# A change to a kernel

A Trainium2 kernel in raw Bass. Each change is traced through the code before it is run; then its result is given, and at the end why.

## The inputs

From the reference program:

~~~python
D_MODEL = 1024
BATCH = 1
SEQ = 512
DEPTH = 1
CTX_LEN = 256
GRID_W = 64
RET_HEADS = 8
RET_DK = 64
RET_DV = 64
QK_WIDTH = RET_HEADS * RET_DK
RET_WIDTH = RET_HEADS * RET_DV
RET_CHUNK = 128
ROPE_PAIRS_PER_AXIS = RET_DK // 4
ROPE_BASE = 10000.0
FNET_GROUPS = 4
FNET_GROUP_DIM = 128
FNET_WIDTH = FNET_GROUPS * FNET_GROUP_DIM
MIX_WIDTH = RET_WIDTH + FNET_WIDTH
Q_OFF = 0
K_OFF = Q_OFF + QK_WIDTH
V_OFF = K_OFF + QK_WIDTH
G_OFF = V_OFF + RET_WIDTH
F_OFF = G_OFF + RET_WIDTH
IN_WIDTH = F_OFF + FNET_WIDTH
PEER_HEADS = 8
PEER_D_KEY = 256
PEER_N_KEYS = 128
PEER_N_EXPERTS = PEER_N_KEYS * PEER_N_KEYS
PEER_TOPK = 16
PEER_BLOCK = 128
N_MOD = 6
EPS = 1e-6
kernel_name = 'hybrid_retention_fnet_peer_dit_layer'
_drawn_inputs = setup_inputs
def setup_inputs(seed: int = 0) -> dict:
    key = jax.random.key(seed)
    ks = jax.random.split(key, 24)
    f32 = jnp.float32
    def nrm(k, shape, scale):
        return jax.random.normal(k, shape, f32) * scale
    def gain(k, shape):
        return 1.0 + 0.05 * jax.random.normal(k, shape, f32)
    base_decay = -(5.0 + jnp.arange(RET_HEADS, dtype=f32)) * np.float32(np.log(2.0))
    return {
        'x': nrm(ks[0], (BATCH, SEQ, D_MODEL), 1.0),
        'c': nrm(ks[1], (BATCH, D_MODEL), 1.0),
        'ctx': nrm(ks[2], (BATCH, CTX_LEN, D_MODEL), 1.0),
        'c_ctx': nrm(ks[3], (D_MODEL,), 1.0),
        'w_ada': nrm(ks[4], (DEPTH, D_MODEL, N_MOD * D_MODEL), 0.5 * D_MODEL ** -0.5),
        'b_ada': nrm(ks[5], (DEPTH, N_MOD * D_MODEL), 0.01),
        'norm_pre_mix': gain(ks[6], (DEPTH, D_MODEL)),
        'norm_post_mix': gain(ks[7], (DEPTH, D_MODEL)),
        'w_in': nrm(ks[8], (DEPTH, D_MODEL, IN_WIDTH), D_MODEL ** -0.5),
        'ret_decay_fwd': base_decay[None, :] + nrm(ks[9], (DEPTH, RET_HEADS), 0.05),
        'ret_decay_bwd': base_decay[None, :] + nrm(ks[10], (DEPTH, RET_HEADS), 0.05),
        'ret_norm_gain': gain(ks[11], (DEPTH, RET_WIDTH)),
        'w_out': nrm(ks[12], (DEPTH, MIX_WIDTH, D_MODEL), MIX_WIDTH ** -0.5),
        'norm_pre_ffn': gain(ks[13], (DEPTH, D_MODEL)),
        'norm_post_ffn': gain(ks[14], (DEPTH, D_MODEL)),
        'peer_w_query': nrm(ks[15], (DEPTH, D_MODEL, PEER_HEADS * PEER_D_KEY), D_MODEL ** -0.5),
        'peer_sub_keys_1': nrm(ks[16], (DEPTH, PEER_N_KEYS, PEER_D_KEY // 2), (PEER_D_KEY // 2) ** -0.5),
        'peer_sub_keys_2': nrm(ks[17], (DEPTH, PEER_N_KEYS, PEER_D_KEY // 2), (PEER_D_KEY // 2) ** -0.5),
        'peer_u': nrm(ks[18], (DEPTH, PEER_N_EXPERTS, D_MODEL), D_MODEL ** -0.5),
        'peer_v': nrm(ks[19], (DEPTH, PEER_N_EXPERTS, D_MODEL), D_MODEL ** -0.5),
    }
def setup_inputs(seed=0):
    import zlib
    import numpy as np
    out = dict(_drawn_inputs(seed))
    spreads = {}
    factors = {'norm_post_ffn': 3.984}
    for name, (base, spread) in spreads.items():
        noise = np.random.default_rng([zlib.crc32(name.encode()), seed]).standard_normal(out[name].shape)
        drawn = base * np.exp(spread * noise) if base else spread * noise
        out[name] = jnp.asarray(drawn.astype(out[name].dtype))
    for name, factor in factors.items():
        out[name] = (out[name] * factor).astype(out[name].dtype)
    return out
~~~

## The kernel

This version passes the check below. Parts that the changes do not touch are left out, as marked.

~~~python
from contextlib import ExitStack
import math
import numpy as np
import concourse.bass as bass
from concourse import mybir
F32 = mybir.dt.float32
F32R = mybir.dt.float32r
U32 = mybir.dt.uint32
F16 = mybir.dt.float16
ALU = mybir.AluOpType
ACT = mybir.ActivationFunctionType
AX = mybir.AxisListType.X
P = 128
D = 1024
KC = D // P
N = 512
TB = N // P
NCTX = 256
CB = NCTX // P
GRID_W = 64
# ... lines 21 to 26 left out
PH = 8
TOPK = 16
CAND = 64
PICKS = PH * TOPK
KEYS = 128
EB = 128
# ... lines 33 to 36 left out
OUT_UNITS = ((0, 2), (0, 3), (1, 2), (1, 3), (0, 0), (0, 1), (1, 0), (1, 1))
Q_BANKS = (0, 1)
ND = 384
TD = ND // P
TOP_ORDER = (3, 0, 1, 2)
# ... lines 42 to 49 stand in the diff
CHUNK_STEPS = CHUNK // TOK_STEP
CHUNKS = ND // CHUNK
GRP = 8
GROUPS_V = EB // GRP
BUFS = 2
# ... lines 55 to 89 stand in the diff
def plan_units():
    units = []
    for piece in (1, 2, 4, 0, 3):
        units += [("in", piece * W512, j) for j in range(4)]
    units += [("out", half * W512, j) for half, j in OUT_UNITS]
    units += [("q", c * P, 0) for c in range(2 * PH)]
    return units
def build(nc, x, ctxt, cols, w_ada, w_in, w_out, w_q, keys, u_t, u_nat, v_nat, rope, dft, dft_small, ident_in,
# ... lines 98 to 101 left out
    with es:
        def sem(name):
            return es.enter_context(nc.semaphore(name))
        base = 16896
        K = 1024
        rA = base
        rC = rA + 32 * K
        rH = rC + 16 * K
        rD = rH + 8 * K
        rE = rD + 16 * K
        rJ = rE + 32 * K
# ... lines 113 to 118 left out
        def at(name, offset, shape, dt=F32):
            return nc.alloc_sbuf_tensor_at(name, [P] + shape, dt, offset=offset)
# ... lines 121 to 128 left out
        dft_hi = at("dft_hi", rA, [2 * TB, N], F32R)
# ... lines 130 to 136 left out
        dft_raw = at("dft_raw", rC, [2 * TB, N])
# ... lines 138 to 141 left out
        part_acc = [at(f"part_acc{g}", (rH if g < 2 else rF) + 4 * K * (g % 2), [D]) for g in range(4)]
        diag = at("diag", rG + 8 * K, [2, D])
        xT = at("xT", rA + 16 * K, [KC, N])
        cxT = at("cxT", rB + 8 * K, [KC, NCTX])
        gate = at("gate", rH, [TB, W512])
        gg_both = at("gg_both", rB + 8 * K, [2, D])
        gg_last = at("gg_last", rH + 4 * K, [D])
# ... lines 149 to 156 stand in the diff
        y_lo = at("y_lo", rE + 8 * K, [2, 2, N], F32R)
        scores = at("scores", rE, [HEADS, N])
        picks = at("picks", rE + 16 * K, [3, TB, PICKS])
        onehot = at("onehot", rE + 16 * K, [2, 3, TOK_STEP, P], F16)
        one_plain = at("one_plain", rE + 28 * K, [2, TOK_STEP, P], F16)
        rope_tmp = at("rope_tmp", rJ, [2, 2, W512])
        cx = at("cx", rJ + 8 * K, [CB, D])
        four_hi = at("four_hi", rJ, [GROUPS, N], F32R)
        four_lo = at("four_lo", rJ + 8 * K, [GROUPS, N], F32R)
        q_t = at("q_t", rJ, [2, N])
        w_f32 = at("w_f32", rJ + 4 * K, [ND])
        picks_h = at("picks_h", rJ + 6 * K, [4, ND, 2], F16)
# ... lines 169 to 176 stand in the diff
        cv_sb = at("cv_sb", rG + 8 * K, [CB, W512])
        ck_sb = at("ck_sb", rG + 12 * K, [CB, W512])
# ... lines 179 to 199 left out
        grp_g = at("grp_g", rF, [BUFS, GRP, ND])
        grp_w = at("grp_w", rF + 24 * K, [BUFS, CHUNKS, GRP, CHUNK])
# ... lines 202 to 208 left out
        ones = small("ones", [P])
# ... lines 210 to 238 left out
        sp_w = small("sp_w", [PICKS])
        sp_act = small("sp_act", [PICKS])
        sp_coef = small("sp_coef", [PICKS])
# ... lines 242 to 245 left out
        ps = es.enter_context(nc.psum_tensor("ps", [P, 8, 512], F32))
        y_banks = ps[:].rearrange("p (t h) n -> p t (h n)", h=2)
        wide = y_banks[:, TB - 1, :]
        eq = ps[:, 2:6, :].rearrange("p b n -> p (b n)").rearrange("p (h k a) -> p h k a", h=PH, k=TOPK)
        cols_in, ident_ld, x_in, cx_in = sem("cols_in"), sem("ident_ld"), sem("x_in"), sem("cx_in")
        rope_in, tail_in, dft_in, x_again = sem("rope_in"), sem("tail_in"), sem("dft_in"), sem("x_again")
# ... lines 252 to 254 left out
        ada_used, split_hi, split_lo, split_used = (
            sem("ada_used"), sem("split_hi"), sem("split_lo"), sem("split_used"))
        iotas, silu_done, lg_step = sem("iotas"), sem("silu_done"), sem("lg_step")
        ada_done, rows_out, modc_done, part_done = sem("ada_done"), sem("rows_out"), sem("modc_done"), sem("part_done")
        mod2_sum, mod2_step, diag_done, gg_sum = sem("mod2_sum"), sem("mod2_step"), sem("diag_done"), sem("gg_sum")
# ... lines 260 to 265 left out
        proj_taken, f_rest, rope_step = sem("proj_taken"), sem("f_rest"), sem("rope_step")
        dft_r, dft_l = sem("dft_r"), sem("dft_l")
# ... lines 268 to 286 left out
        ptr_done, ptr_taken = sem("ptr_done"), sem("ptr_taken")
        blk_in = [sem(f"blk_in{i}") for i in range(U_RING)]
        u_hi, act_done, gelu_done = sem("u_hi"), sem("act_done"), sem("gelu_done")
# ... lines 290 to 296 stand in the diff
        cur_done, oh_done, w_mm, w_evac = sem("cur_done"), sem("oh_done"), sem("w_mm"), sem("w_evac")
        w_stored = [sem("w_stored0"), sem("w_stored1")]
        v_hi, v_lo, coef_done, coef_r, coef_l, v_mm = (
            sem("v_hi"), sem("v_lo"), sem("coef_done"), sem("coef_r"), sem("coef_l"), sem("v_mm"))
        grp_in = [sem(f"grp_in{i}") for i in range(BUFS)]
# ... lines 302 to 322 left out
        n_proj = 5
# ... lines 324 to 326 left out
        parts = 4 * KC
# ... lines 328 to 334 left out
        def _(sp):
# ... lines 336 to 349 left out
            for kc in range(KC):
                sp.dma_start(ada_w[kc][:], w_ada[kc * P:(kc + 1) * P, 0:2 * D]).then_inc(ada_in[kc], 16)
            for n in range(n_units):
                if n == 8:
                    sp.dma_start(dft_raw[:], dft).then_inc(dft_in, 16)
# ... lines 355 to 363 left out
            def load_u(b):
                if b >= U_RING:
                    sp.wait_ge(u_lo, b - U_RING + 1)
                sp.dma_start(blk_raw[b % U_RING][:], u_t[b:b + 1, :, :].rearrange("a p n -> p (a n)"),
                             ).then_inc(blk_in[b % U_RING], 16)
            def store_w(chunk, piece):
                e = EB // CHUNK_STEPS
                dst = w_dram[chunk:chunk + 1, :, :].rearrange("a p n -> p (a n)")
                sp.dma_start(dst[:, piece * (e * CHUNK):(piece + 1) * (e * CHUNK)],
                             w_stage[:, chunk % 2, piece * e:(piece + 1) * e, :].rearrange("p b t -> p (b t)"),
                             ).then_inc(w_stored[chunk % 2], 16)
            def load_v(b):
                if b >= U_RING:
                    sp.wait_ge(v_lo, b - U_RING + 1)
                else:
                    sp.wait_ge(u_lo, EB - U_RING + b + 1)
                sp.dma_start(blk_raw[b % U_RING][:], v_nat[b * P:(b + 1) * P, :]).then_inc(blk_in[b % U_RING], 16)
# ... lines 381 to 388 left out
            for b in range(EB):
                if b + U_RING < EB:
                    load_u(b + U_RING)
# ... lines 392 to 398 stand in the diff
                        store_w(stored // CHUNK_STEPS, stored % CHUNK_STEPS)
                        stored += 1
            assert stored == CHUNKS * CHUNK_STEPS
            for half in range(2):
                sp.wait_ge(w_stored[half], 16 * CHUNK_STEPS * (CHUNKS // 2))
# ... lines 404 to 412 left out
        def _(pool):
            pool.iota(iota_b[:], [[1, P]], base=0, channel_multiplier=0,
                      allow_small_or_imprecise_dtypes=True).then_inc(iotas, 1)
            pool.iota(iota_k[:], [[1, TOPK]], base=0, channel_multiplier=0,
                      allow_small_or_imprecise_dtypes=True).then_inc(iotas, 1)
            pool.iota(ck_pos[:, 0, :], [[-P, CB]], base=NCTX - 1, channel_multiplier=-1,
                      allow_small_or_imprecise_dtypes=True).then_inc(iotas, 1)
            pool.iota(ck_pos[:, 1, :], [[P, CB]], base=0, channel_multiplier=1,
                      allow_small_or_imprecise_dtypes=True).then_inc(iotas, 1)
            pool.iota(delta[:], [[1, P]], base=0, channel_multiplier=-1,
                      allow_small_or_imprecise_dtypes=True).then_inc(iotas, 1)
            pool.iota(pos_rows[:, 0, :], [[1, P]], base=1, channel_multiplier=0,
                      allow_small_or_imprecise_dtypes=True).then_inc(iotas, 1)
            pool.iota(pos_rows[:, 1, :], [[-1, P]], base=P, channel_multiplier=0,
                      allow_small_or_imprecise_dtypes=True).then_inc(iotas, 1)
            pool.memset(ones[:], 1.0).then_inc(iotas, 1)
            pool.memset(blocks[:], 0.0).then_inc(iotas, 1)
            pool.wait_ge(iotas, 9)
            for a in range(2):
                pool.memset(blocks[64 * a:64 * a + 64, 64 * a:64 * a + 64], 1.0).then_inc(iotas, 1)
            pool.wait_ge(iotas, 11)
            pool.memset(row_start[:, 0:1], 0.0).then_inc(iotas, 1)
            for i0, i1, at0, width in ((1, 4, 16, 8), (4, 8, 40, 4), (8, 16, 56, 1)):
                pool.iota(row_start[:, i0:i1], [[width, i1 - i0]], base=at0, channel_multiplier=0,
                          allow_small_or_imprecise_dtypes=True).then_inc(iotas, 1)
            pool.iota(low_bits[:], [[0, 1]], base=15, channel_multiplier=0).then_inc(iotas, 1)
            pool.wait_ge(split_used, 16)
            pool.memset(state[0][:, 0, :, :], 0.0).then_inc(iotas, 1)
            pool.memset(state[1][:, 0, :, :], 0.0).then_inc(iotas, 1)
            def rest(b):
                pool.wait_ge(u_hi, b + 1)
# ... lines 444 to 454 stand in the diff
                rest(b)
                for k in due:
# ... lines 457 to 463 left out
            for i in (0, 2):
# ... lines 465 to 467 left out
                pool.tensor_tensor(fin[:, tb, :], fin[:, tb, :], x2_back[:, tb, :], ALU.add).then_inc(fin_done[1], 1)
        @block.scalar
        def _(act):
# ... lines 471 to 480 left out
            def squares(srcs, to, first):
                for m, (src, bank) in enumerate(srcs):
                    if first + m:
                        act.wait_ge(sq_done, first + m)
# ... lines 485 to 498 left out
            def round_full(src, dst, m):
                act.wait_ge(full_done, m + 1)
                act.activation(dst, src, ACT.Copy).then_inc(full_hi, 1)
            for kc in range(KC):
                act.wait_ge(tr_done, 2 * kc + 1)
                act.activation(xT[:, kc, :], ps[:, 4 + 2 * kc % 4, :], ACT.Copy).then_inc(xt_taken, 1)
            act.wait_ge(ada_done, 1)
            act.activation(mod_rows[0:2, 0:D], ps[0:2, 0:2, :].rearrange("p a n -> p (a n)"),
                           ACT.Copy).then_inc(rows_out, 1)
            def round_unit(n):
# ... lines 509 to 518 left out
                act.activation(ws_hi[slot(s)][:], raw[:, n % RAW, :], ACT.Copy).then_inc(split_hi, 1)
            def take_piece(p):
                act.wait_ge(split_used, 4 * p + 4)
                for tb in range(TB):
                    src = ps[:, x_banks[p][tb], :]
                    dst, f = [(k_sb[:, tb, :], ACT.Copy), (v_sb[:, tb, :], ACT.Copy), (f_hi[:, tb, :], ACT.Copy),
                              (q_sb[:, tb, :], ACT.Copy), (gate[:, tb, :], ACT.Silu)][p]
                    act.activation(dst, src, f).then_inc(proj_taken, 1)
                for cb in range(CB if p < 2 else 0):
# ... lines 528 to 537 stand in the diff
                            round_full(xT[:, kc, :], hT_hi[:, kc, :], 2 * kc)
                            round_full(cxT[:, kc, :], cT_hi[:, kc, :], 2 * kc + 1)
                if 0 < p < n_proj - 1:
                    take_piece(p - 1)
# ... lines 542 to 559 stand in the diff
            def round_y(g):
                for t in range(2):
# ... lines 562 to 564 left out
                    act.activation(y_hi[:, g % 2, t, :], ps[:, 2 * g + t, :], ACT.Copy).then_inc(y_r, 1)
            def round_four(g):
                act.wait_ge(dft2_done, g + 1)
                act.activation(four_hi[:, g, :], ps[:, 2 * g, :], ACT.Copy).then_inc(four_r, 1)
# ... lines 569 to 582 left out
            act.wait_ge(iotas, 7)
# ... lines 584 to 646 left out
            def take_q(m):
# ... lines 648 to 650 left out
                act.activation(q_t[:, m % 2, :], ps[:, Q_BANKS[m % 2], :], ACT.Copy).then_inc(q_taken, 1)
# ... lines 652 to 656 left out
            def round_u(b, used, used_value):
                act.wait_ge(blk_in[b % U_RING], 16 * (b // U_RING + 1))
                act.wait_ge(used, used_value)
                act.activation(ws_hi[b % 2][:], blk_raw[b % U_RING][:], ACT.Copy).then_inc(u_hi, 1)
            def gelu(b):
                act.wait_ge(act_done, b + 1)
                if b >= 2:
                    act.wait_ge(g_out[b % 2], 16 * (b // 2))
# ... lines 665 to 670 stand in the diff
                              g_dram[:, g * GRP * ND:(g + 1) * GRP * ND]).then_inc(grp_in[buf], 16)
                act.dma_start(grp_w[:, buf, :, :, :].rearrange("p a b t -> p a (b t)"),
                              w_dram[:, :, g * GRP * CHUNK:(g + 1) * GRP * CHUNK].rearrange("a p n -> p a n"),
                              ).then_inc(grp_in[buf], 16)
            def take_w(q):
                chunk, k = divmod(q, CHUNK_STEPS)
                if k == 0 and chunk >= 2:
                    act.wait_ge(w_stored[chunk % 2], 16 * CHUNK_STEPS * (chunk // 2))
                act.wait_ge(w_mm, q + 1)
                for r in range(2):
                    t0 = TOK_STEP * k + 4 * r
# ... lines 682 to 687 stand in the diff
            take_q(2 * PH - 1)
            for b in range(EB):
                if b + 2 < EB:
                    round_u(b + 2, act_done, b + 1)
                gelu(b)
                if b == EXP_AT:
                    act.wait_ge(top_step, search_steps)
# ... lines 695 to 721 stand in the diff
                            act.wait_ge(g_out[half], 16 * (EB // 2))
                    load_group(b // GRP + BUFS - 1)
# ... lines 724 to 726 left out
            act.wait_ge(v_lo, EB)
            for i, tb in enumerate(FIN_ORDER):
                if tb < TD:
                    act.wait_ge(v_whole, tb + 1)
                else:
                    act.wait_ge(rows_used, 2 * PICKS)
# ... lines 733 to 738 left out
        def _(dve):
            dve.wait_ge(silu_done, 1)
            steps = [0]
            def lgs(ins):
                steps[0] += 1
                ins.then_inc(lg_step, 1)
# ... lines 745 to 756 left out
            dve.wait_ge(iotas, 7)
# ... lines 758 to 871 left out
            def scan(d):
# ... lines 873 to 875 left out
                for n in range(TB):
# ... lines 877 to 883 left out
                    for a in range(2):
                        own = blocks_of(ps[:, n, :], a)
                        if n:
                            ins = dve.tensor_tensor(blocks_of(new, a), blocks_of(new, a), own, ALU.add)
                        else:
                            ins = dve.tensor_copy(blocks_of(new, a), own)
# ... lines 890 to 1048 left out
            for m in range(KC + 1):
                if m < KC:
# ... lines 1051 to 1054 left out
                    dve.tensor_scalar(full2[:, m % 2, :], ps[:, 2 + m % 4, :], mod2_a[:, m:m + 1], mod2[:, 1, m:m + 1],
                                      ALU.mult, ALU.add).then_inc(full_done, 1)
# ... lines 1057 to 1065 left out
            def step(ins, wait=True):
                n[0] += 1
                ins.then_inc(top_step, 1)
# ... lines 1069 to 1095 left out
                    rest_unit(28 + m)
                    take_pair(m - 3)
# ... lines 1098 to 1105 stand in the diff
                    best_keys((tb,), (k,), [(h, a) for h in range(PH) for a in range(2)], between)
                first, second = tv[k][:, 0, :, :], tv[k][:, 1, :, :]
                for i0, i1, at0, width in ((0, 1, 0, 16), (1, 4, 16, 8), (4, 8, 40, 4), (8, 16, 56, 1)):
                    shape = [P, PH, i1 - i0, width]
                    dst = cand[:, :, at0:at0 + (i1 - i0) * width].rearrange("p h (i j) -> p h i j", j=width)
                    step(dve.tensor_tensor(dst, first[:, :, i0:i1].unsqueeze(3).broadcast_to(shape),
                                           second[:, :, 0:width].unsqueeze(2).broadcast_to(shape), ALU.add), i0 == 8)
                top16([cand[:, h, :] for h in range(PH)], [first[:, h, :] for h in range(PH)],
                      [cp[:, h * TOPK:(h + 1) * TOPK] for h in range(PH)], PH, between)
                step(dve.tensor_scalar(cp_at[:, 0, :], cp[:], 56, 2, ALU.is_ge, ALU.mult))
                step(dve.scalar_tensor_tensor(cp_at[:, 1, :], cp[:], 40, cp_at[:, 0, :], ALU.is_ge, ALU.add))
                step(dve.scalar_tensor_tensor(cp_at[:, 2, :], cp[:], 16, cp_at[:, 1, :], ALU.is_ge, ALU.add))
                step(dve.tensor_tensor(cp_at[:, 3, :], low_bits[:].broadcast_to([P, PICKS]), cp_at[:, 2, :],
                                       ALU.logical_shift_right))
                step(dve.tensor_tensor(cp_at[:, 4, :], cp[:], cp_at[:, 3, :], ALU.bitwise_and))
                step(dve.tensor_copy(cpf[:, 0, :], cp[:]), False)
                step(dve.tensor_copy(cpf[:, 1, :], cp_at[:, 4, :]), False)
                step(dve.tensor_copy(tif[:, 1, :, :], ti[k][:, 1, :, :]), False)
                step(dve.tensor_copy(tif[:, 0, :, 0:1], ti[k][:, 0, :, 0:1]), False)
                step(dve.tensor_tensor(tif[:, 0, :, 1:TOPK], ti[k][:, 0, :, 1:TOPK], ti[k][:, 0, :, 0:TOPK - 1],
                                       ALU.subtract), False)
                step(dve.tensor_copy(sm[:, 0:PH], first[:, :, 0]))
                for half in range(2):
                    step(dve.tensor_tensor(eq.rearrange("p h k a -> p (h k) a"),
                                           cpf[:, half, :].unsqueeze(2).broadcast_to([P, PICKS, TOPK]),
                                           (iota_k if half else row_start)[:].unsqueeze(1).broadcast_to([P, PICKS, TOPK]),
                                           ALU.is_equal if half else ALU.is_ge))
                    step(dve.tensor_tensor(eq, eq, tif[:, half, :, :].unsqueeze(2).broadcast_to([P, PH, TOPK, TOPK]),
                                           ALU.mult))
                    step(dve.tensor_reduce(picks[:, half, tb, :], eq.rearrange("p h k a -> p (h k) a"), AX, ALU.add))
                    between()
                step(dve.tensor_tensor(picks[:, 2, tb, :].rearrange("p (h k) -> p h k", h=PH), first,
                                       sm[:, 0:PH].unsqueeze(2).broadcast_to([P, PH, TOPK]), ALU.subtract))
            rows_done = [0]
            def some_rows(count):
# ... lines 1141 to 1153 stand in the diff
                              ALU.add).then_inc(soft_step, 1)
            dve.wait_ge(soft_step, 1)
# ... lines 1156 to 1160 left out
            dve.tensor_copy(sp_w[:], picks[:, 2, TD, :]).then_inc(sp_w_done, 1)
            def twice(row):
                return row.unsqueeze(2).broadcast_to([P, ND, 2])
            for r in range(2):
                dve.wait_ge(ptr_done, r + 1)
                dve.tensor_copy(picks_h[:, r, :, :], twice(ps[:, 2 + r, 0:ND])).then_inc(ptr_taken, 1)
            dve.wait_ge(ptr_done, 3)
            dve.tensor_scalar(w_f32[:], ps[:, 4, 0:ND], W_SCALE, None, ALU.mult).then_inc(ptr_taken, 1)
            dve.wait_ge(ptr_taken, 3)
            dve.tensor_copy(picks_h[:, 2, :, :], twice(w_f32[:])).then_inc(ptr_taken, 1)
            dve.wait_ge(ptr_taken, 4)
            dve.tensor_tensor(picks_h[:, 3, :, :], twice(w_f32[:]), picks_h[:, 2, :, :], ALU.subtract).then_inc(ptr_taken, 1)
            dve.wait_ge(ptr_taken, 5)
# ... lines 1174 to 1177 left out
            def one_hots(q):
# ... lines 1179 to 1182 left out
                if q >= 2:
                    dve.wait_ge(w_mm, q - 1)
                    dve.wait_ge(oh_done, q - 1)
# ... lines 1186 to 1188 left out
                dve.tensor_tensor(pairs(onehot[:, p, 0, :, :]), pairs(one_plain[:, p, :, :]), over_keys(2), ALU.mult)
                dve.tensor_tensor(pairs(onehot[:, p, 1, :, :]), pairs(one_plain[:, p, :, :]), over_keys(3),
# ... lines 1191 to 1203 stand in the diff
                for _ in range(count):
                    mix_row(mixed[0])
                    mixed[0] += 1
# ... lines 1207 to 1210 left out
            for b in range(PART_A, EB):
                if b == REST_DVE:
                    dve.wait_ge(u_lo, REST_DVE)
                if b >= REST_DVE:
                    rest_u(b)
# ... lines 1216 to 1231 stand in the diff
                                  grp_g[:, buf, k, :].rearrange("p (a t) -> p a t", t=CHUNK),
                                  grp_w[:, buf, :, k, :], ALU.mult).then_inc(coef_done, 1)
            def rests(b):
                p = b % V_RING
                dve.wait_ge(v_hi, b + 1)
                dve.tensor_tensor(vs_lo[p][:], blk_raw[b % U_RING][:], vs_hi[p][:].bitcast(F32),
                                  ALU.subtract).then_inc(v_lo, 1)
                dve.wait_ge(coef_r, b + 1)
                dve.tensor_tensor(coef_lo[:, p, :], coef[:, b % 2, :], coef_hi[:, p, :].bitcast(F32),
                                  ALU.subtract).then_inc(coef_l, 1)
# ... lines 1242 to 1248 stand in the diff
                dve.wait_ge(ysq_done, TB + i + 1)
                dve.tensor_scalar(ss[:, tb:tb + 1], ss[:, tb:tb + 1], 1.0 / D, EPS, ALU.mult, ALU.add).then_inc(yms_done, 1)
# ... lines 1251 to 1255 left out
                if i % 2:
                    dve.wait_ge(y_scaled, TB + i + 1)
                    dve.tensor_tensor(fin[:, tb, :], fin[:, tb, :], x2_back[:, tb, :], ALU.add).then_inc(fin_done[0], 1)
        @block.tensor
        def _(pe):
# ... lines 1261 to 1304 left out
            def transpose_pair(m):
                if m >= 4:
                    pe.wait_ge(qk_taken, m - 3)
                for tb in range(TB):
# ... lines 1309 to 1324 stand in the diff
                if d:
                    pe.wait_ge(st_taken, 2 * TB)
                else:
                    pe.wait_ge(proj_taken, 20)
# ... lines 1329 to 1339 left out
            for p in range(n_proj):
                for j in range(4):
                    s = 4 * p + j
# ... lines 1343 to 1350 stand in the diff
                    rows_of = [(hT_hi, hT_lo, tb, x_banks[p][tb]) for tb in range(TB)]
                    rows_of += [(cT_hi, cT_lo, cb, c_banks[p][cb]) for cb in range(len(c_banks[p]))]
                    for r, (th, tl, tb, bank) in enumerate(rows_of):
                        if j == 0 and bank_free[p][r]:
# ... lines 1355 to 1360 stand in the diff
                                col = slice(tb * P, (tb + 1) * P)
                                last = split_mm(ps[:, bank, :], hi[:, kk, col], lo[:, kk, col], th[:, kc, :],
                                                tl[:, kc, :], kc == 0, kc == KC - 1)
                                continue
                            last = split_mm(ps[:, bank, :], th[:, kc, tb * P:(tb + 1) * P], tl[:, kc, tb * P:(tb + 1) * P],
                                            hi[:, kk, :], lo[:, kk, :], kc == 0, kc == KC - 1)
                    last.then_inc(split_used, 1)
            pe.wait_ge(rope_step, 5 * TB)
            pe.wait_ge(st_taken, 4 * TB)
            for m in range(4):
                transpose_pair(m)
# ... lines 1372 to 1374 left out
            def dft1(g):
                for t in range(2):
# ... lines 1377 to 1381 left out
                    else:
                        pe.wait_ge(proj_taken, 24)
# ... lines 1384 to 1459 left out
            def out_part(s, tb, start, stop):
                half, j = OUT_UNITS[s - 20]
# ... lines 1462 to 1516 left out
            def query_part(m, kc):
# ... lines 1518 to 1522 left out
                if kc == KC - 1:
                    last.then_inc(split_used, 1)
# ... lines 1525 to 1537 left out
            def products(b, p, free):
                pe.wait_ge(u_lo, b + 1)
                if free is not None:
                    pe.wait_ge(gelu_done, free)
                hi = ws_hi[p][:].rearrange("p (c n) -> p c n", c=KC)
                lo = ws_lo[p][:].rearrange("p (c n) -> p c n", c=KC)
                for kc in range(KC):
                    last = split_mm(ps[:, p, 0:ND], hi[:, kc, :], lo[:, kc, :], hT_hi[:, kc, 0:ND], hT_lo[:, kc, 0:ND],
                                    kc == 0, kc == KC - 1)
                last.then_inc(act_done, 1)
            def spread(q, p, free):
                pe.wait_ge(oh_done, q + 1)
                if free is not None:
                    pe.wait_ge(w_evac, free)
                for t in range(TOK_STEP):
                    o = ps[:, 2 + t // 4, (t % 4) * P:(t % 4 + 1) * P]
                    for r in range(2):
                        last = pe.matmul(o, onehot[:, p, 2, t, :], onehot[:, p, r, t, :], start=r == 0, stop=r == 1)
# ... lines 1556 to 1572 stand in the diff
                return j // 8 * 7 + j % 8
            for j in range(16):
                part(j, PART_A + j, q0(j), 2 * q0(j) if q0(j) else None)
            with pe.Fori(1, STEPS // 14) as i:
                for j in range(16):
                    part(j, 16 * i + (PART_A + j), 14 * i + q0(j), 28 * i + 2 * q0(j))
            for j in range(STEPS // 14 * 16, PART_END - PART_A):
                part(j, PART_A + j, q0(j), 2 * q0(j))
            with pe.Fori(PART_END // 2, EB // 2) as i:
                for p in range(2):
# ... lines 1583 to 1589 stand in the diff
                        last = split_mm(ps[:, 2 * tb + half, :], coef_hi[:, p, tok], coef_lo[:, p, tok],
                                        vs_hi[p][:, col], vs_lo[p][:, col], first, final)
                    if final:
# ... lines 1593 to 1599 stand in the diff
                mix_experts(p, p, first=p == 0)
            with pe.Fori(1, EB // V_RING - 1) as i:
                for p in range(V_RING):
                    mix_experts(V_RING * i + p, p)
            for p in range(V_RING):
                mix_experts(EB - V_RING + p, p, final=p == V_RING - 1)
def tables():
    rows = N // GRID_W
# ... lines 1608 to 1623 left out
    return rope, np.ascontiguousarray(big.astype(f)), np.ascontiguousarray(small.astype(f)), np.eye(P, dtype=f)
# ... lines 1625 to 1643 left out
def kernel(**inputs):
# ... lines 1645 to 1650 left out
    g_dram = nc.dram_tensor("g_dram", [P, EB * ND + 1024], F32).ap()
    w_dram = nc.dram_tensor("w_dram", [CHUNKS, P, EB * CHUNK], F32).ap()
# ... lines 1653 to 1656 left out
~~~

## The check

Each version is built for the chip and then run in the instruction-level simulator with its race detector on. The run must end, and the outputs must be finite and agree with the reference within bounds. A version can fail by a data race, a semaphore race, a deadlock, NaN or inf, wrong values, a read of memory that it has not written, or a refusal by the build. The simulator fills memory that was never written with NaN and refuses most reads of bytes that still belong to an earlier tile.

## Change 1, to the kernel above

~~~diff
--- before.py
+++ after.py
@@ -42,8 +42,8 @@
 FIN_ORDER = (3, 0, 1, 2)
 TOK_STEP = 8
 STEPS = ND // TOK_STEP
-PART_A = 46
-EXP_AT = PART_A - 4
+PART_A = 54
+EXP_AT = PART_A - 3
 REST_DVE = PART_A + 2
 PART_END = PART_A + STEPS // 7 * 8 + STEPS % 7
 CHUNK = 64
@@ -55,35 +55,46 @@
 U_RING = 4
 V_RING = 4
 G_RING = 6
+G_EARLY = 9
 W_SCALE = 2.0 ** 14
 def spreads_after(b):
     if not PART_A <= b < PART_END or (b - PART_A) % 8 == 7:
         return None
     return (b - PART_A) // 8 * 7 + (b - PART_A) % 8
-EARLY_BLOCKS = 2
-SEARCH_ROWS = 12
+SEARCH_ROWS = ((0,) * 12, (0,) * 12, (1,) * 12, (1, 2) * 6)
 EARLY_ROWS = 6
-MIX_FROM = 122
+FIRST_ROWS = sum(map(sum, SEARCH_ROWS)) + EARLY_ROWS
+STORED_AT = PART_END + CHUNK_STEPS
+V_ACT = 11
+MIX_V = V_ACT + 3
 def share(count, i, n):
     return (i + 1) * count // n - i * count // n
 def act_rows(b):
-    if b < PART_A:
+    if b < PART_A or PART_END <= b < STORED_AT:
         return 0
     if b < PART_END:
         return 3 if spreads_after(b) is None else 1
-    late = PICKS - EARLY_BLOCKS * SEARCH_ROWS - EARLY_ROWS - STEPS - 3 * (PART_END - PART_A - STEPS)
-    return share(late, b - PART_END, MIX_FROM - PART_END) if b < MIX_FROM else 0
+    if b >= EB:
+        return 1 if b < EB + V_ACT else 0
+    late = PICKS - V_ACT - FIRST_ROWS - STEPS - 3 * (PART_END - PART_A - STEPS)
+    return share(late, b - STORED_AT, EB - STORED_AT)
 def mix_rows(b):
-    if b < MIX_FROM or b >= 2 * EB - 4:
-        return 0
-    if b < EB:
-        return 1
-    late = PICKS - (EB - MIX_FROM)
-    return share(late, b - EB, EB - 4)
+    return share(PICKS, b - MIX_V, EB - 4 - MIX_V) if MIX_V <= b < EB - 4 else 0
+def row_slot(k):
+    return k % (G_EARLY if k < FIRST_ROWS else G_RING)
+def row_turn(k):
+    return sum(row_slot(i) == row_slot(k) for i in range(k))
+def row_behind(k):
+    return max([i for i in range(k) if row_slot(i) == row_slot(k)], default=None)
 def gathers_at():
-    used = [14 + 9 * k // 8 for k in range(EARLY_BLOCKS * SEARCH_ROWS)] + [PART_A - 3] * EARLY_ROWS
-    used += [b for b in range(PART_A, EB) for _ in range(act_rows(b))]
-    first = [used[k - G_RING] + 2 if k >= G_RING else 10 + k for k in range(PICKS)]
+    third = sum(SEARCH_ROWS[2])
+    used = [19 + 5 * k // 4 for k in range(third)] + [34 + k for k in range(sum(SEARCH_ROWS[3]))]
+    used += [PART_A - 2] * EARLY_ROWS + [b for b in range(PART_A, EB + V_ACT) for _ in range(act_rows(b))]
+    first = []
+    for k in range(PICKS):
+        due = max(14 + k, used[k] - 5)
+        behind = row_behind(k)
+        first.append(due if behind is None else max(due, used[behind] + 2))
     return [[k for k in range(PICKS) if first[k] == b] for b in range(REST_DVE)]
 C_C, C_BADA, C_NPM, C_NPF, C_POST, C_RET, C_DECP, C_DECH, C_END = 0, 16, 64, 72, 80, 96, 100, 108, 124
 ROPE_KINDS = 6
@@ -149,8 +160,8 @@
         raw = at("raw", rD, [RAW, D])
         blk_raw = [at(f"blk_raw{i}", (rD, rD + 4 * K, rC, rC + 4 * K)[i], [D]) for i in range(U_RING)]
         g_buf = at("g_buf", rD + 8 * K, [2, ND])
-        row_at = (rH, rJ, rJ + 12 * K, rD + 12 * K, rC + 8 * K, rC + 12 * K)
-        rows = [at(f"rows{i}", row_at[i], [D]) for i in range(G_RING)]
+        row_at = (rH, rJ, rJ + 12 * K, rD + 12 * K, rC + 8 * K, rC + 12 * K, rJ + 8 * K, rE + 22 * K, rE + 26 * K)
+        rows = [at(f"rows{i}", row_at[i], [D]) for i in range(G_EARLY)]
         ws_hi = [at(f"ws_hi{i}", rE + 8 * K * i, [D], F32R) for i in range(SPLIT)]
         ws_lo = [at(f"ws_lo{i}", rE + 8 * K * i + 4 * K, [D], F32R) for i in range(SPLIT)]
         y_hi = at("y_hi", rE, [2, 2, N], F32R)
@@ -169,8 +180,8 @@
         coef = at("coef", rE + 16 * K, [2, ND])
         coef_hi = at("coef_hi", rE + 19 * K, [V_RING, ND], F32R)
         coef_lo = at("coef_lo", rE + 25 * K, [V_RING, ND], F32R)
-        vs_hi = [at(f"vs_hi{i}", (rE, rE + 8 * K, rA + 16 * K, rA + 24 * K)[i], [D], F32R) for i in range(V_RING)]
-        vs_lo = [at(f"vs_lo{i}", (rE, rE + 8 * K, rA + 16 * K, rA + 24 * K)[i] + 4 * K, [D], F32R) for i in range(V_RING)]
+        vs_hi = [at(f"vs_hi{i}", (rJ + 4 * K, rE, rE + 8 * K, rA + 16 * K)[i], [D], F32R) for i in range(V_RING)]
+        vs_lo = [at(f"vs_lo{i}", (rJ + 4 * K, rE, rE + 8 * K, rA + 16 * K)[i] + 4 * K, [D], F32R) for i in range(V_RING)]
         q_sb = at("q_sb", rF, [TB, W512])
         k_sb = at("k_sb", rF + 8 * K, [TB, W512])
         v_sb = at("v_sb", rG, [TB, W512])
@@ -290,7 +301,7 @@
         u_lo = sem("u_lo")
         x2_out, x2_in, h2_done, ids_done = (
             sem("x2_out"), sem("x2_in"), sem("h2_done"), sem("ids_done"))
-        rows_in = [sem(f"rows_in{i}") for i in range(G_RING)]
+        rows_in = [sem(f"rows_in{i}") for i in range(G_EARLY)]
         rows_used, sp_w_done, sp_gelu, sp_coef_done = (
             sem("rows_used"), sem("sp_w_done"), sem("sp_gelu"), sem("sp_coef_done"))
         g_out = [sem("g_out0"), sem("g_out1")]
@@ -392,7 +403,7 @@
                 else:
                     load_v(b + U_RING - EB)
                 q = spreads_after(b)
-                for _ in range(2 if b >= PART_END else q is not None and q >= CHUNK_STEPS):
+                for _ in range(b >= PART_END or q is not None and q >= CHUNK_STEPS):
                     if stored < CHUNKS * CHUNK_STEPS:
                         if stored % CHUNK_STEPS == 0:
                             sp.wait_ge(w_evac, 2 * CHUNK_STEPS * (stored // CHUNK_STEPS + 1))
@@ -444,11 +455,11 @@
                 pool.tensor_tensor(ws_lo[b % 2][:], blk_raw[b % U_RING][:], ws_hi[b % 2][:].bitcast(F32),
                                    ALU.subtract).then_inc(u_lo, 1)
             def gather(k):
-                if k >= G_RING:
-                    pool.wait_ge(rows_used, k - G_RING + 1)
-                pool.indirect_dma_start(rows[k % G_RING][:], None, u_nat if k < PICKS else v_nat,
+                if row_behind(k) is not None:
+                    pool.wait_ge(rows_used, row_behind(k) + 1)
+                pool.indirect_dma_start(rows[row_slot(k)][:], None, u_nat if k < PICKS else v_nat,
                                         bass.IndirectOffsetOnAxis(ids[:, k % PICKS:k % PICKS + 1], 0),
-                                        ).then_inc(rows_in[k % G_RING], 16)
+                                        ).then_inc(rows_in[row_slot(k)], 16)
             begun = False
             placed = gathers_at()
             for b, due in enumerate(placed):
@@ -528,10 +539,16 @@
                     src = ps[:, c_banks[p][cb], :]
                     act.activation([ck_sb, cv_sb][p][:, cb, :], src, ACT.Copy,
                                    scale=[DH ** -0.5, 1.0][p]).then_inc(proj_taken, 1)
+            def round_dft(m):
+                act.wait_ge(split_used, 4 * (n_proj - 1) + m + 1)
+                act.activation(dft_hi[:, 2 * m:2 * m + 2, :], dft_raw[:, 2 * m:2 * m + 2, :], ACT.Copy).then_inc(dft_r, 1)
             for p in range(n_proj):
                 for j in range(4):
                     if p == n_proj - 1 and j == 2:
                         take_piece(p - 1)
+                    if p == n_proj - 1 and j == 3:
+                        act.wait_ge(dft_in, 16)
+                        round_dft(0)
                     round_unit(4 * p + j)
                     if p == 0:
                         for kc in range(2 * j, 2 * j + 2):
@@ -542,18 +559,13 @@
             def take_pair(m):
                 act.wait_ge(qk_tr, m + 1)
                 act.activation((kT if m < 4 else qT)[:, m % 4, :], ps[:, m % 4, :], ACT.Copy).then_inc(qk_taken, 1)
-            def round_dft(m):
-                act.activation(dft_hi[:, 2 * m:2 * m + 2, :], dft_raw[:, 2 * m:2 * m + 2, :], ACT.Copy).then_inc(dft_r, 1)
-            act.wait_ge(dft_in, 16)
-            act.wait_ge(split_used, 4 * n_proj)
-            round_dft(0)
+            round_dft(1)
+            round_dft(2)
             for m in range(4):
                 take_pair(m)
-            round_dft(1)
+            round_dft(3)
             for m in range(4, 8):
                 take_pair(m)
-            round_dft(2)
-            round_dft(3)
             act.wait_ge(tail_in, 32)
             act.activation(dfs_hi[:], dfs_raw[:], ACT.Copy).then_inc(dft_r, 1)
             take_piece(n_proj - 1)
@@ -665,6 +677,14 @@
                 act.activation(g_buf[:, b % 2, :], ps[:, b % 2, 0:ND], ACT.Gelu).then_inc(gelu_done, 1)
                 act.wait_ge(gelu_done, b + 1)
                 act.dma_start(g_dram[:, b * ND:(b + 1) * ND], g_buf[:, b % 2, :]).then_inc(g_out[b % 2], 16)
+            def load_first_g(piece):
+                k = slice(piece * GRP // 2, (piece + 1) * GRP // 2)
+                act.dma_start(grp_g[:, 0, k, :].rearrange("p k n -> p (k n)"),
+                              g_dram[:, k.start * ND:k.stop * ND]).then_inc(grp_in[0], 16)
+            def load_first_w(piece):
+                a = slice(2 * piece, 2 * piece + 2)
+                act.dma_start(grp_w[:, 0, a, :, :].rearrange("p a b t -> p a (b t)"),
+                              w_dram[a, :, 0:GRP * CHUNK].rearrange("a p n -> p a n")).then_inc(grp_in[0], 16)
             def load_group(g):
                 buf = g % BUFS
                 act.dma_start(grp_g[:, buf, :, :].rearrange("p k n -> p (k n)"),
@@ -682,6 +702,19 @@
                     src = ps[:, 2 + r, :].rearrange("p (t b) -> p b t", t=4)
                     act.activation(w_stage[:, chunk % 2, :, t0:t0 + 4], src, ACT.Copy,
                                    scale=1.0 / W_SCALE).then_inc(w_evac, 1)
+            def round_v(b):
+                act.wait_ge(blk_in[b % U_RING], 16 * ((EB + b) // U_RING + 1))
+                if b == 0:
+                    act.wait_ge(oh_done, STEPS)
+                elif b == 1:
+                    act.wait_ge(act_done, EB - 1)
+                elif b < V_RING:
+                    act.wait_ge(act_done, EB)
+                else:
+                    act.wait_ge(v_mm, b - V_RING + 1)
+                act.activation(vs_hi[b % V_RING][:], blk_raw[b % U_RING][:], ACT.Copy).then_inc(v_hi, 1)
+                act.wait_ge(coef_done, b + 1)
+                act.activation(coef_hi[:, b % V_RING, :], coef[:, b % 2, :], ACT.Copy).then_inc(coef_r, 1)
             round_u(0, *unit_used(n_units - 4))
             take_q(2 * PH - 2)
             round_u(1, *unit_used(n_units - 3))
@@ -695,27 +728,20 @@
                     act.activation(picks[:, 2, :, :], picks[:, 2, :, :], ACT.Exp).then_inc(exp_done, 1)
                 if spreads_after(b) is not None:
                     take_w(spreads_after(b))
-                if b == MIX_FROM - 1:
+                if b in (STORED_AT - 4, STORED_AT - 2):
+                    act.wait_ge(w_stored[0], 16 * CHUNK_STEPS * (CHUNKS // 2))
+                    load_first_g((b - STORED_AT + 4) // 2)
+                if EB - 7 <= b < EB - 4:
+                    act.wait_ge(w_stored[1], 16 * CHUNK_STEPS * (CHUNKS // 2))
+                    load_first_w(b - EB + 7)
+                if b == EB - 2:
+                    round_v(0)
+            for b in range(EB):
+                if b:
+                    round_v(b)
+                if b == MIX_V - 1:
                     act.wait_ge(rows_used, PICKS)
                     act.activation(sp_act[:], sp_act[:], ACT.Gelu).then_inc(sp_gelu, 1)
-                if b == EB - 6:
-                    for half in range(2):
-                        act.wait_ge(w_stored[half], 16 * CHUNK_STEPS * (CHUNKS // 2))
-                    for g in range(BUFS - 1):
-                        load_group(g)
-            def round_v(b):
-                act.wait_ge(blk_in[b % U_RING], 16 * ((EB + b) // U_RING + 1))
-                if b < 2:
-                    act.wait_ge(act_done, EB - 1 + b)
-                elif b < V_RING:
-                    act.wait_ge(act_done, EB)
-                else:
-                    act.wait_ge(v_mm, b - V_RING + 1)
-                act.activation(vs_hi[b % V_RING][:], blk_raw[b % U_RING][:], ACT.Copy).then_inc(v_hi, 1)
-                act.wait_ge(coef_done, b + 1)
-                act.activation(coef_hi[:, b % V_RING, :], coef[:, b % 2, :], ACT.Copy).then_inc(coef_r, 1)
-            for b in range(EB):
-                round_v(b)
                 if b % GRP == 0 and b // GRP + BUFS - 1 < GROUPS_V:
                     if b // GRP + BUFS - 1 == GROUPS_V - 1:
                         for half in range(2):
@@ -1098,8 +1124,8 @@
             for m in range(2 * PH - 3, 2 * PH):
                 take_pair(m)
             def act_row(k):
-                dve.wait_ge(rows_in[k % G_RING], 16 * (k // G_RING + 1))
-                dve.tensor_tensor_reduce(rows[k % G_RING][:], rows[k % G_RING][:], wide, 1.0, 0.0, ALU.mult, ALU.add,
+                dve.wait_ge(rows_in[row_slot(k)], 16 * (row_turn(k) + 1))
+                dve.tensor_tensor_reduce(rows[row_slot(k)][:], rows[row_slot(k)][:], wide, 1.0, 0.0, ALU.mult, ALU.add,
                                          sp_act[:, k:k + 1]).then_inc(rows_used, 1)
             def search(tb, k, between):
                 if tb not in TOP_ORDER[0:2]:
@@ -1141,13 +1167,15 @@
                 for _ in range(count):
                     act_row(rows_done[0])
                     rows_done[0] += 1
+            def rows_between(counts):
+                left = iter(counts)
+                return lambda: some_rows(next(left))
             for i, tb in enumerate(TOP_ORDER):
-                search(tb, i % 2, (lambda: some_rows(1)) if i >= 2 else (lambda: None))
+                search(tb, i % 2, rows_between(SEARCH_ROWS[i]))
                 if tb == TD:
                     dve.scalar_tensor_tensor(ids[:], picks[:, 0, tb, :], 128.0, picks[:, 1, tb, :], ALU.mult,
                                              ALU.add).then_inc(ids_done, 1)
             assert n[0] == search_steps, (n[0], search_steps)
-            assert rows_done[0] == EARLY_BLOCKS * SEARCH_ROWS
             some_rows(EARLY_ROWS)
             dve.wait_ge(exp_done, 1)
             dve.tensor_reduce(sm[:], picks[:, 2, :, :].rearrange("p b (h k) -> p (b h) k", h=PH), AX,
@@ -1191,13 +1219,13 @@
                                   ALU.mult).then_inc(oh_done, 1)
             def mix_row(k):
                 g = PICKS + k
-                dve.wait_ge(rows_in[g % G_RING], 16 * (g // G_RING + 1))
+                dve.wait_ge(rows_in[row_slot(g)], 16 * (row_turn(g) + 1))
                 if k == 0:
                     dve.wait_ge(rows_used, PICKS)
-                    ins = dve.tensor_scalar(wide, rows[g % G_RING][:], sp_coef[:, 0:1], None, ALU.mult)
+                    ins = dve.tensor_scalar(wide, rows[row_slot(g)][:], sp_coef[:, 0:1], None, ALU.mult)
                 else:
                     dve.wait_ge(rows_used, g)
-                    ins = dve.scalar_tensor_tensor(wide, rows[g % G_RING][:], sp_coef[:, k:k + 1], wide, ALU.mult, ALU.add)
+                    ins = dve.scalar_tensor_tensor(wide, rows[row_slot(g)][:], sp_coef[:, k:k + 1], wide, ALU.mult, ALU.add)
                 ins.then_inc(rows_used, 1)
             mixed = [0]
             def mix_some(count):
@@ -1216,16 +1244,10 @@
                 if spreads_after(b) is not None:
                     one_hots(spreads_after(b))
                 some_rows(act_rows(b))
-                if b == MIX_FROM:
-                    dve.wait_ge(sp_gelu, 1)
-                    dve.tensor_tensor(sp_coef[:], sp_act[:], sp_w[:], ALU.mult).then_inc(sp_coef_done, 1)
-                    dve.wait_ge(sp_coef_done, 1)
-                mix_some(mix_rows(b))
-            assert rows_done[0] == PICKS
             def coefficients(b):
                 buf, k = b // GRP % BUFS, b % GRP
                 if k == 0:
-                    dve.wait_ge(grp_in[buf], 32 * (b // (GRP * BUFS) + 1))
+                    dve.wait_ge(grp_in[buf], 32 * (b // (GRP * BUFS) + 1) + (48 if buf == 0 else 0))
                 if b >= 2:
                     dve.wait_ge(coef_l, b - 1)
                 dve.tensor_tensor(coef[:, b % 2, :].rearrange("p (a t) -> p a t", t=CHUNK),
@@ -1242,7 +1264,13 @@
             for b in range(EB):
                 coefficients(b)
                 rests(b)
-                mix_some(mix_rows(EB + b))
+                some_rows(act_rows(EB + b))
+                if b == MIX_V:
+                    dve.wait_ge(sp_gelu, 1)
+                    dve.tensor_tensor(sp_coef[:], sp_act[:], sp_w[:], ALU.mult).then_inc(sp_coef_done, 1)
+                    dve.wait_ge(sp_coef_done, 1)
+                mix_some(mix_rows(b))
+            assert rows_done[0] == PICKS
             assert mixed[0] == PICKS
             dve.wait_ge(x2_in, 16)
             for i, tb in enumerate(FIN_ORDER):
@@ -1309,16 +1337,18 @@
                     src = (k_sb if m < 4 else q_sb)[:, tb, (m % 4) * P:(m % 4 + 1) * P]
                     last = pe.transpose(ps[:, m % 4, tb * P:(tb + 1) * P], src, ident[:])
                 last.then_inc(qk_tr, 1)
-            def sum_parts():
-                pe.wait_ge(part_done, parts)
-                pe.wait_ge(iotas, 8)
-                pe.wait_ge(proj_taken, 16)
-                pe.wait_ge(f_rest, TB)
-                for g in range(4):
-                    for c in range(KC):
-                        last = pe.matmul(ps[:, 4, g * KC + c:g * KC + c + 1], part_acc[g][:, c * P:(c + 1) * P],
-                                         ones[:, 0:1], start=True, stop=True)
-                last.then_inc(mod2_sum, 1)
+            def sum_parts(first, last):
+                if first == 0:
+                    pe.wait_ge(part_done, parts)
+                    pe.wait_ge(iotas, 8)
+                    pe.wait_ge(proj_taken, 16)
+                    pe.wait_ge(f_rest, TB)
+                for u in range(first, last):
+                    g, c = divmod(u, KC)
+                    ins = pe.matmul(ps[:, 4, u:u + 1], part_acc[g][:, c * P:(c + 1) * P], ones[:, 0:1], start=True,
+                                    stop=True)
+                if last == parts:
+                    ins.then_inc(mod2_sum, 1)
             def states(d):
                 pe.wait_ge(ckw_done, CB * (d + 1))
                 pe.wait_ge(kw_done, (TB - 1) * (d + 1))
@@ -1343,8 +1373,6 @@
                     pe.wait_ge(split_lo, s + 1)
                     if p == 0:
                         pe.wait_ge(full_lo, 4 * j + 4)
-                    if p == 3 and j == 3:
-                        sum_parts()
                     if p == 4 and j in (1, 2):
                         states(j - 1)
                     hi, lo = unit_k(s)
@@ -1355,6 +1383,9 @@
                             pe.wait_ge(proj_taken, bank_free[p][r])
                         if p == 4 and j == 0 and r == 0:
                             pe.wait_ge(mod2_step, 1)
+                        if p == 3 and j:
+                            i = TB * (j - 1) + tb
+                            sum_parts(i * parts // (3 * TB), (i + 1) * parts // (3 * TB))
                         for kk in range(2):
                             kc = 2 * j + kk
                             if p == 4:
@@ -1556,17 +1587,20 @@
                 last.then_inc(w_mm, 1)
             for b in range(2):
                 products(b, b, None)
-            with pe.Fori(1, PART_A // 2) as i:
+            with pe.Fori(1, PART_A // 2 - 1) as i:
                 for p in range(2):
                     products(2 * i + p, p, 2 * i + (p - 1))
+            products(PART_A - 2, 0, PART_A - 3)
             pe.wait_ge(soft_step, 3)
             for r in range(3):
                 for tb in range(TD):
                     last = pe.transpose(ps[:, 2 + r, tb * P:(tb + 1) * P], picks[:, r, tb, :], ident[:])
                 last.then_inc(ptr_done, 1)
-            pe.wait_ge(ptr_taken, 3)
+            products(PART_A - 1, 1, PART_A - 2)
             def part(j, blk, q, free):
                 products(blk, j % 2, blk - 1)
+                if j == 0 and free is None:
+                    pe.wait_ge(ptr_taken, 3)
                 if j % 8 < 7:
                     spread(q, q0(j) % 2, free)
             def q0(j):
@@ -1583,7 +1617,9 @@
                     products(2 * i + p, p, 2 * i + (p - 1))
             def mix_experts(b, p, first=False, final=False):
                 pe.wait_ge(coef_l, b + 1)
-                for tb in range(TD):
+                for tb in (1, 2, 0) if first else range(TD):
+                    if first and tb == 0:
+                        pe.wait_ge(gelu_done, EB)
                     for half in range(2):
                         tok = slice(tb * P, (tb + 1) * P)
                         col = slice(half * 512, half * 512 + 512)
@@ -1593,7 +1629,6 @@
                         last.then_inc(v_whole, 1)
                 if not final:
                     last.then_inc(v_mm, 1)
-            pe.wait_ge(gelu_done, EB)
             pe.wait_ge(w_evac, 2 * STEPS)
             pe.wait_ge(oh_done, STEPS)
             for p in range(V_RING):
~~~

### Trace

1. Hunks in order.
- Constants: PART_A 54, EXP_AT 51, REST_DVE 56, PART_END 54+48+6 = 108, STORED_AT 116, FIRST_ROWS 36, V_ACT 11, MIX_V 14. New row schedules, slots and turns.
- Buffers: `rows` 6 to 8 at rJ+8K, rE+22K, rE+26K. `vs_hi/lo[0]` at rJ+4K, the others shifted by one. Three more `rows_in`.
- SP: one store per block after PART_END.
- Pool: `row_behind` waits.
- ACT: `round_dft` with its own wait and earlier placement; `load_first_g/w`; `round_v(0)` at b 126; `sp_act` Gelu at V block 13.
- DVE: row slots, `rows_between`, activation rows and mixing moved into the V loop, `grp_in` count +48.
- PE: `sum_parts` in 12 portions, products 52 and 53 around the transposes, first `mix_experts` in order 1, 2, 0.

2. Row totals. Search rows are 12 + 18 = 30, plus 6 gives 36. Blocks 54..107 give 48·1 + 6·3 = 66, total 102. Then `late` = 128-11-36-48-18 = 15 over 116..127, and 11 in the V loop: 128. `mix_rows` shares 128 over 14..123. Both final asserts hold. `next(left)` has 12 entries per search. The passing code made exactly 12 calls in searches 2 and 3 (its assert of 24). Searches 0 and 1 skip the inner `best_keys` call, so they cannot call more often.

3. Slots. k = 0..35 use k%9: 33, 34, 35 go to 6, 7, 8, and k = 36 goes to slot 0 behind row 27. k = 39 goes to slot 3 behind 30, and 42 to slot 0 behind 36. `16 * (row_turn(k) + 1)` counts exactly the earlier gathers on that semaphore, and `rows_used >= row_behind(k) + 1` keeps only one in flight. The page on DMA warns that in-flight transfers sharing a semaphore can fill each other's count; that does not arise here.

4. Can Pool and DVE lock during the search? Positions: k=0 at 14, k=9 at max(23, 25, 21) = 25, k=29 at 46, k=35 at max(49, 47, 50) = 50, k=36 at 51, k=38 at 53, k=39..41 at 54. ACT stops at b=51 on `top_step`, having rounded block 53, so Pool can reach 53. The search needs rows 0..29, gathered by 46. Gather 35 waits for row 26, gathered at 43. Rows 30..35 come by 50. No cycle. `first[42]` is 56, outside `placed`; the tail loop is left out, as is its previous form.

5. PE near 52. The Fori covers 2..51; products(52) waits gelu_done 51, reached before ACT stops. After exp, PE transposes, then products(53) waits gelu_done 52. ACT b=53 needs act_done 54 for block 55, which follows. `ptr_taken` 3 is awaited in `part` at j=0 with free None, the first spread only. Products 53 and 54 write banks 1 and 0, transposes banks 2..4, so the delayed wait covers what spread(0) overwrites.

6. New row buffers. `rows6` rJ+8K..12K overlaps `picks_h` (rJ+6K..12K). `rows7`, `rows8` at rE+22K..30K overlap `onehot` (16K..28K) and `one_plain` (28K..32K), but not `picks` (16K..22K). All three slots end with row 35; DVE consumes it before writing either structure. Are weight slots still live there? The first gather to slot 7 sits at Pool block 21, after query matmuls. Other buffers of unseen lines cannot be checked.

7. Stores and first loads. SP issues 40 pieces at q 8..47 and 8 at b 108..115: 48. ACT at 112 waits w_stored[0] = 384; its last piece is issued at SP b=107. At 121 it waits w_stored[1] = 384, issued by SP b=115. `load_first_g` writes rF..rF+12K and reads g blocks 0..7; gelu(112) already waited g_out for all earlier even blocks, and gelu(111) for odd blocks to 109. `load_first_w` writes rF+24K..36K after both waits and reads fully stored chunks. grp_in[0] gets 2·16 + 3·16 = 80; DVE waits 32+48 = 80, then 112 for group 2. Group 2 is issued after round_v(8), hence coef_done 9, so neither count nor buffer is early.

8. round_v(0) at ACT b=126. blk_in[0] must be 16·33; SP b=124 issues load_v(0) after u_lo 125. The target rJ+4K..12K holds w_f32 and picks_h; `oh_done` 48 covers their readers. coef_done 1 needs DVE to pass rest_u(127), whose u_hi came at ACT b=125, and grp_in 80, issued by 123. DVE's coef write over onehot follows stores, evacuation, then w_mm 48. gelu(126) precedes, so products(127) can run, then gelu(127).
vs[1] at rE waits act_done 127 (block 126 used slot 0). vs[2] at rE+8K waits 128, vs[3] too.

9. PE first mix: tb 1 and 2 use banks 2..5, guarded by w_evac 96 and the earlier ptr_taken; tb 0 uses banks 0 and 1 after gelu_done 128. Order among banks does not alter sums, and v_mm follows the last matmul. The final block keeps the v_whole order.

10. sp_act: DVE finishes row 127 in V block 10; ACT waits 128 at block 13, then DVE block 14 waits sp_gelu. rests(14) needs round_v(14), after that Gelu. `wide` stays readable until mix row 0, which waits rows_used 128.

11. sum_parts now first waits at unit 13, on proj_taken 16. ACT's take_piece(2) comes after round_unit(15). Would round_unit(15) need unit 13? `round_u(0, *unit_used(n_units - 4))` shows a ring of 4, so it needs unit 11. No cycle there. f_rest and part_done on DVE are left out; they would lock only if placed behind something needing unit 13, such as a split of unit 17. Portions run 0..2 up to 29..32, each column once. Bank 4 was already used amid open p=3 groups, so it is not theirs; each start clears bits, not data. q_sb overwrites part_acc only after split_used 16, hence after unit 15.

12. round_dft(m) waits 17+m and writes rA+4K·m. Units of piece 4 finish kc 2m, 2m+1 by then; with hT_hi laid out chunk by chunk at rA that slice is free. Its address and dft_lo's are left out. round_dft(0) before round_unit(19) needs unit 16, hence mod2_step; rounds 16..18 and take_piece(3) precede it. It locks only if DVE holds mod2_step behind unit 19's split, which is not shown. dft_r stays in order 0..3.

13. Weighing. Counts, slots and waits close on every printed path. The riskiest new access is vs_hi[0] over picks_h, closed by `act.wait_ge(oh_done, STEPS)`. Remaining doubt is the DVE order around units 13..19 and unseen addresses, with deadlock the likeliest alternative. The forecast is a pass.

Verdict before the run: it passes the check (chance of passing: 81 in 100).

### Result

The version passed the check.

## Why change 1 passed

A near version failed with a data race:

~~~text
RaceCondition: Single-core race (core 0)
WRITE(q_sb_134) without proper synchronization with prior op READ(part_acc3_80) which is PE instruction #606, but this WRITE is only synchronized with PE instructions through #605.
Prior Instruction I-8523 :  PE Matmult out=[dt.float32@ps_set+2077:[[4096, 128], [1, 1]]] in=[dt.float32@ones_171_set:[[128, 128], [1, 1]], dt.float32@part_acc3_80_set+640:[[1024, 128], [1, 128]]] start_tensor_calc=True stop_tensor_calc=True tile_size=(128, 128) tile_position=(0, 0) 
[cut]
~~~

From that version to this one:

~~~diff
--- before.py
+++ after.py
@@ -1384,4 +1384,7 @@
                         if p == 4 and j == 0 and r == 0:
                             pe.wait_ge(mod2_step, 1)
+                        if p == 3 and j:
+                            i = TB * (j - 1) + tb
+                            sum_parts(i * parts // (3 * TB), (i + 1) * parts // (3 * TB))
                         for kk in range(2):
                             kc = 2 * j + kk
@@ -1393,7 +1396,4 @@
                             last = split_mm(ps[:, bank, :], th[:, kc, tb * P:(tb + 1) * P], tl[:, kc, tb * P:(tb + 1) * P],
                                             hi[:, kk, :], lo[:, kk, :], kc == 0, kc == KC - 1)
-                        if p == 3 and j:
-                            i = TB * (j - 1) + tb
-                            sum_parts(i * parts // (3 * TB), (i + 1) * parts // (3 * TB))
                     last.then_inc(split_used, 1)
             pe.wait_ge(rope_step, 5 * TB)
~~~

The place most easily broken is the end of the spread-out `sum_parts`. `q_sb` at `rF` takes 8 KiB and lies over `part_acc[2]` and `part_acc[3]`. ACT writes it in `take_piece(3)` after `act.wait_ge(split_used, 4 * p + 4)`, that is 16. That increment sits on the last `split_mm` of unit 15: `last.then_inc(split_used, 1)`. Here each portion is issued before its row's products, so the final portion (u = 29, 30, 31) precedes that matmul. The TensorE page says that matmuls complete in program order, so count 16 covers the sums.

In the near version the portion followed the row's `split_mm`, while `last` still named that earlier matmul. The three last sums then ran after the increment. The message fits: output 2077 is 4·512 + 29, input `part_acc3` + 640 is column chunk 5, hence u = 29, the first sum of the final portion. The write to `q_sb` was synchronized with PE only through #605, and the sum is #606. The placement comes from the code, the race from the message.

In the kernel before the change, `sum_parts()` ran whole before unit 15's products, under the same increment.

On a chip. No chip run of this version is shown, and a pass in the simulator leaves that open.

The trace in hindsight. The forecast was right. Step 11 decided it: "q_sb overwrites part_acc only after split_used 16, hence after unit 15", though it did not spell out that the increment sits on a matmul issued after the last sums. Step 4 is false at "k=39..41 at 54": 14 + 41 = 55, so k=41 is due at 55. Step 6 is false at "The first gather to slot 7 sits at Pool block 21": used[7] = 27, so it is block 22. Neither alters a conclusion. Steps 2, 6, 11 and 12 rested partly on left-out lines (inner calls of the search, other buffers, DVE order for f_rest and mod2_step, addresses of hT_hi and dft_lo). The pass settles those doubts for the simulator only.

To carry over. When work is split up and interleaved with a loop whose last instruction carries the semaphore, check that every new read of a reused buffer is issued before the incrementing matmul, since the count covers nothing issued after it.
